# A change to a kernel

A Trainium2 kernel in Tile. Each change is traced through the code before it is run; then its result is given, and at the end why.

## The inputs

From the reference program:

~~~python
D_MODEL = 1024
BATCH = 1
SEQ = 1024
DEPTH = 2
DEC_BATCH = 8
DEC_SEQ = 4
PAST_LEN = 8192
PAGE_SIZE = 128
N_A_LAYERS = DEPTH // 2
N_B_LAYERS = DEPTH - N_A_LAYERS
GROUP_SIZE = 16
N_GROUPS = D_MODEL // GROUP_SIZE
STATE_N = 64
HEAD_DIM = 64
N_HEADS = D_MODEL // HEAD_DIM
N_KV_HEADS = 4
Q_PER_KV = N_HEADS // N_KV_HEADS
WINDOW = 128
D_FF = 4 * D_MODEL
EPS = 1e-6
DT_MIN = 1e-3
DT_MAX = 1e-1
F32 = jnp.float32
kernel_name = "yoco_s5_swa_sink_decoder_step"
_drawn_inputs = setup_inputs
def setup_inputs(seed: int = 0) -> dict:
    key = jax.random.key(seed)
    ks = jax.random.split(key, 32)
    def nrm(k, shape, scale):
        return jax.random.normal(k, shape, F32) * scale
    n_idx = jnp.arange(STATE_N, dtype=F32)
    a_shape = (N_A_LAYERS, N_GROUPS, STATE_N)
    return {
        "x_prompt": nrm(ks[0], (BATCH, SEQ, D_MODEL), 1.0),
        "x_sample": nrm(ks[1], (DEC_BATCH, DEC_SEQ, D_MODEL), 1.0),
        "state_ssm_re": nrm(ks[2], (N_A_LAYERS, DEC_BATCH, N_GROUPS, STATE_N), 0.5),
        "state_ssm_im": nrm(ks[3], (N_A_LAYERS, DEC_BATCH, N_GROUPS, STATE_N), 0.5),
        "cache_k": nrm(ks[4], (DEC_BATCH, WINDOW, N_KV_HEADS, HEAD_DIM), 1.0),
        "cache_v": nrm(ks[5], (DEC_BATCH, WINDOW, N_KV_HEADS, HEAD_DIM), 1.0),
        "norm_mix": 1.0 + nrm(ks[6], (DEPTH, D_MODEL), 0.02),
        "norm_ffn": 1.0 + nrm(ks[7], (DEPTH, D_MODEL), 0.02),
        "ssm_a_re": -0.5 + nrm(ks[8], a_shape, 0.01),
        "ssm_a_im": math.pi * n_idx + nrm(ks[9], a_shape, 0.01),
        "ssm_log_dt": jax.random.uniform(ks[10], (N_A_LAYERS, N_GROUPS), F32,
                                         minval=math.log(DT_MIN), maxval=math.log(DT_MAX)),
        "ssm_b_re": nrm(ks[11], (N_A_LAYERS, N_GROUPS, STATE_N, GROUP_SIZE), (2 * GROUP_SIZE) ** -0.5),
        "ssm_b_im": nrm(ks[12], (N_A_LAYERS, N_GROUPS, STATE_N, GROUP_SIZE), (2 * GROUP_SIZE) ** -0.5),
        "ssm_c_re": nrm(ks[13], (N_A_LAYERS, N_GROUPS, GROUP_SIZE, STATE_N), (2 * STATE_N) ** -0.5),
        "ssm_c_im": nrm(ks[14], (N_A_LAYERS, N_GROUPS, GROUP_SIZE, STATE_N), (2 * STATE_N) ** -0.5),
        "ssm_d": nrm(ks[15], (N_A_LAYERS, D_MODEL), 0.5),
        "ssm_w_glu": nrm(ks[16], (N_A_LAYERS, D_MODEL, 2 * D_MODEL), D_MODEL ** -0.5),
        "kv_norm": 1.0 + nrm(ks[17], (D_MODEL,), 0.02),
        "w_kv": nrm(ks[18], (D_MODEL, 2 * N_KV_HEADS * HEAD_DIM), D_MODEL ** -0.5),
        "k_norm": 1.0 + nrm(ks[19], (HEAD_DIM,), 0.02),
        "w_q": nrm(ks[20], (N_B_LAYERS, D_MODEL, N_HEADS * HEAD_DIM), D_MODEL ** -0.5),
        "q_norm": 1.0 + nrm(ks[21], (N_B_LAYERS, HEAD_DIM), 0.02),
        "attn_sinks": nrm(ks[22], (N_B_LAYERS, N_HEADS), 0.5),
        "w_o": nrm(ks[23], (N_B_LAYERS, N_HEADS * HEAD_DIM, D_MODEL), (N_HEADS * HEAD_DIM) ** -0.5),
        "w_up": nrm(ks[24], (DEPTH, D_MODEL, D_FF), D_MODEL ** -0.5),
        "w_down": nrm(ks[25], (DEPTH, D_FF, D_MODEL), D_FF ** -0.5),
    }
def setup_inputs(seed=0):
    import zlib
    import numpy as np
    out = dict(_drawn_inputs(seed))
    spreads = {}
    factors = {'ssm_a_re': 14.255, 'kv_norm': 2.865, 'k_norm': 2.827, 'q_norm': 8.0, 'attn_sinks': 8.0}
    for name, (base, spread) in spreads.items():
        noise = np.random.default_rng([zlib.crc32(name.encode()), seed]).standard_normal(out[name].shape)
        drawn = base * np.exp(spread * noise) if base else spread * noise
        out[name] = __import__('jax').numpy.asarray(drawn.astype(out[name].dtype))
    for name, factor in factors.items():
        out[name] = (out[name] * factor).astype(out[name].dtype)
    return out
~~~

## The kernel

This version passes the check below. Parts that the changes do not touch are left out, as marked.

~~~python
import math
from contextlib import ExitStack
import numpy as np
from concourse import mybir
import concourse.bass as bass
F=mybir.dt.float32; R=mybir.dt.float32r; I32=mybir.dt.int32
AF=mybir.ActivationFunctionType; OP=mybir.AluOpType
P=128; D=1024; NT=1056; NB=352; KT=8; DFF=4096; EPS=1e-6
G=64; LC=8; NCH=128
SLOT=2176
TOK=[128*j for j in range(8)]+[NT-P]
NEG=-1e30
SLOPES=[float(2.0**(-8.0*(h+1)/16)) for h in range(16)]
def host_consts():
# ... lines 15 to 28 left out
    c2=np.arange(32); kq,kb=3-c2//8,c2%8
# ... lines 30 to 37 left out
class Core:
    def __init__(self, ctx, tc, I, consts):
# ... lines 40 to 49 left out
        self.ident=self.cst[:,0:128]
        self.mask16=self.cst[:,128:144]
        self.selg=self.cst[0:2,144:272]
        self.bones=self.cst[:,272:274]; self.slopeS=self.cst[:,274:278]
        self.sink=self.sm(16); self.nsink=self.sm(16); self.sinkS=self.sm(4); self.nsinkS=self.sm(4)
        self.gqk=self.sm(2)
        self.gcol=g.tile([P,48],F,name="gcol")
# ... lines 57 to 65 left out
        self.rtok=self.sm(9)
        self.wi=0; self.wfree=None
    def psum(self, **tags):
        self.pools.close()
        self.pp={t:self.pools.enter_context(self.tc.tile_pool(name="ps_"+t,bufs=n,space=bass.MemoryType.PSUM,reuse_waits="tile")) for t,n in tags.items()}
    auxtag="aux"
    def bank(self, tag=None):
        tag=tag or self.auxtag
        return self.pp[tag].tile([P,512],F,name="b_"+tag,tag="b_"+tag)
    def slot(self, i, dt=F, shape=(P,SLOT)):
        return self.g.tile(list(shape),dt,name=f"S{i}",tag=f"S{i}")
    def wt(self, i, dt=F, shape=(P,1024)):
# ... lines 78 to 80 left out
    def new_rt(self):
        self.rt=self.g.tile([P,2464],F,name="rt",tag="rt")
        self.rbc=self.rt[:,0:NT]; self.tqa=self.rt[:,NT:2464]
        self.tq=[self.tqa[:,i*NB:(i+1)*NB] for i in range(4)]
# ... lines 85 to 90 left out
    def split(self, i, raw, gam=None, eng=None):
        nc=self.nc; kt,m=raw.shape[1],raw.shape[2]
        hi=self.wt(3+i,R,(P,kt,m)); lo=self.wt(6+i,R,(P,kt,m))
        if gam is None:
            nc.scalar.copy(hi,raw)
            (eng or nc.vector).tensor_tensor(lo,raw,hi.bitcast(F),op=OP.subtract)
        else:
            for k in range(kt):
                nc.scalar.mul(hi[:,k,:],raw[:,k,:],gam[:,k:k+1])
# ... lines 100 to 106 stand in the diff
            if j.get('w') is None: continue
            c=j.get('wid',lru[0]); lru.remove(c); lru.append(c); wid[i]=c
            at.setdefault(i-j.get('la',3),[]).append((0,i))
            at.setdefault(i-j.get('sa',2),[]).append((1,i))
        def loads(k):
            for o,i in at.get(k,[]):
                if o==0: raws[i]=self.load(wid[i],*jobs[i]['w'])
        def splits(k):
            for o,i in at.get(k,[]):
# ... lines 116 to 121 stand in the diff
            if 'pre' in j: j['pre']()
            if prev is not None: prev()
            splits(i)
            prev=j['mm'](ws.pop(i,None))
        if prev is not None: prev()
    def acc_tile(self):
        return [self.bank("acc") for _ in range(3)]
    late=()
    def mm_tile(self, ps, hi, lo, c0, X, start=True, stop=True, mid=None, kts=None):
        nc=self.nc; K=len(X)
        for k in (kts if kts is not None else range(K)):
            if self.late and k: self.late.pop(0)()
            if mid is not None: mid(k)
            x=X[k]
            for part,w in ((0,hi),(1,hi),(0,lo)):
                wk=w[:,k,c0:c0+P]
                for nb in range(3):
                    nc.tensor.matmul(ps[nb][:,:NB],wk,x[:,part,nb*NB:(nb+1)*NB],
                        start=start and k==0 and part==0 and w is hi, stop=stop and k==K-1 and w is lo)
# ... lines 141 to 143 left out
    def xsplit(self, x, i, gam=None):
        t=self.hl(i)
        for p in range(2): self.xpart(x,t,gam,p)
        return t
# ... lines 148 to 161 left out
    def rms_tok(self):
        nc=self.nc
        ps=self.bank()
        for j in range(9):
            nc.tensor.matmul(ps[:,j:j+1],self.acc[:,TOK[j]:TOK[j]+P],self.ones,start=True,stop=True)
        r=self.rtok
        nc.vector.tensor_scalar(r,ps[:,:9],1.0/D,EPS,op0=OP.mult,op1=OP.add)
        nc.gpsimd.tensor_tensor(r,r,self.mhalf[:,:9],op=OP.pow)
        return r
    def bcast_tok(self, r, dst):
        nc=self.nc
        for j0,n in ((0,4),(4,4),(8,1)):
            ps=self.bank()
            for j in range(j0,j0+n):
                nc.tensor.transpose(ps[:,(j-j0)*P:(j-j0+1)*P],r[:,j:j+1].to_broadcast([P,P]),self.ident)
# ... lines 177 to 183 stand in the diff
            def mm(w):
# ... lines 185 to 192 stand in the diff
                    for nb in range(3):
                        sl=slice(nb*NB,(nb+1)*NB)
                        t=self.tmp(); q=self.tmp()
                        nc.vector.scalar_tensor_tensor(t,ps[nb][:,:NB],0.0,self.rbc[:,sl],op0=OP.max,op1=OP.mult)
                        nc.scalar.square(s[:,0,sl],t)
                        nc.gpsimd.tensor_tensor(q,t,t,op=OP.mult)
                        nc.vector.tensor_tensor(s[:,1,sl],q,s[:,0,sl].bitcast(F),op=OP.subtract)
# ... lines 200 to 204 left out
        def down(e,mp):
            def mm(w):
# ... lines 207 to 218 left out
                else:
                    self.mm_tile(pss[0],w[0],w[1],0,Hs)
                    ev(0)
                    self.mm_tile(pss[1],w[0],w[1],P,Hs)
                if mp==3:
                    for k in range(4): free.append(hs.pop(4*e+k)[0])
                return lambda: ev(1)
            return dict(w=(w_down[e*512:(e+1)*512,mp*256:(mp+1)*256].rearrange("(k p) m -> p k m",p=P),4,256),mm=mm)
        for e in range(8):
# ... lines 228 to 234 stand in the diff
        mult,add,sub=OP.mult,OP.add,OP.subtract
        x_t=[s[:,0:2048].rearrange("p (r d) -> p r d",r=2) for s in S[9:13]]
        def pc(t,a,n): return t[:,a:a+n]
        v3=lambda ap,g: ap.rearrange("p (g n) -> p g n",g=g)
        E_=[pc(S[i],0,1024).rearrange("p (c g k) -> p c g k",c=2,g=4) for i in (0,1)]
        U_=[v3(pc(S[i],1024,1152),8) for i in (0,1)]
        PT_=[v3(pc(S[i],0,1024),8) for i in (2,3)]
        Q_=[pc(S[i],1024,1152).rearrange("p (c g t e) -> p c g t e",c=2,g=4,t=9) for i in (2,3)]
        T_=[v3(pc(S[i],0,1024),8) for i in (4,5)]
        H_=pc(S[4],1024,1096).rearrange("p (c g k) -> p c g k",c=2,g=4)
        dt0=pc(S[5],1024,576); dt1=pc(S[5],1600,576)
        S2=pc(S[6],0,1088).rearrange("p (c g k) -> p c g k",c=2,g=4)
        zy=v3(pc(S[6],1088,1088),8)
        Z_=pc(S[7],0,1024).rearrange("p (c g k) -> p c g k",c=2,g=4)
        zs=v3(pc(S[7],1024,512),4)
        Kd=[pc(S[7],1536+240*i,240) for i in (0,1)]
        pt0=pc(S[8],0,512); pt1=pc(S[8],512,512)
        P_=pc(S[8],1024,1024).rearrange("p (c g t e) -> p c g t e",c=2,g=4,t=8)
        xsb=[v3(W[4],8),v3(W[7],8)]; zt=v3(W[5],8); uf=W[8].rearrange("p (g r c) -> p g r c",g=8,r=8)
        xst=[v3(X[3][:,0:1024],8),v3(X[4][:,0:1024],8)]
        Bd=[W[2][:,256*i:256*i+256].rearrange("p (c g e) -> p c g e",c=2,g=4) for i in (0,1)]
        rt=self.rt; ac=self.accs
        Bg=pc(rt,0,1024).rearrange("p (c g e) -> p c g e",c=2,g=32)
        Cq=pc(rt,1024,1024).rearrange("p (c g e) -> p c g e",c=2,g=32)
        B16=pc(ac,0,1024).rearrange("p (c g e) -> p c g e",c=2,g=32)
        A8=pc(ac,1024,512).rearrange("p (c g e) -> p c g e",c=2,g=32)
        h0=pc(ac,1536,512).rearrange("p (c b g) -> p c b g",c=2,b=8)
        ex=self.ex
        ap9=pc(ex,0,576).rearrange("p (c g t) -> p c g t",c=2,g=32)
        Shi=pc(ex,576,512).rearrange("p (c b g) -> p c b g",c=2,b=8)
        Hf=pc(ex,1088,64).rearrange("p (c g) -> p c g",c=2)
        rho8=pc(ex,1152,32); rp=pc(ex,1184,8); Dg=pc(ex,1192,8); ssq=pc(ex,1200,9)
        dma=nc.sync.dma_start
        W0=W[0]
# ... lines 269 to 289 stand in the diff
                dma(hn[:,c,h,:],I[nm][0,4*h:4*h+4].rearrange("b (a g) n -> (b a) (g n)",g=2))
        sk=X[2][:,0:1024]
        dma(sk[0:16,0:512],self.C['sel'])
        dma(sk[0:16,512:513],I['attn_sinks'].rearrange("o h -> h o"))
        dma(sk[0:1,528:544],I['attn_sinks'])
# ... lines 295 to 374 stand in the diff
            eng.tensor_tensor(t[0],a[1],b[1],op=mult)
            eng.tensor_tensor(o[1],a[0],b[1],op=mult)
            eng.tensor_tensor(t[1],a[1],b[0],op=mult)
            eng.tensor_tensor(o[0],o[0],t[0],op=sub)
            eng.tensor_tensor(o[1],o[1],t[1],op=add)
        def grow(eng,tab,lo,n,seed,tw):
            t=[tw[i][:,0:32*n].rearrange("p (g e) -> p g e",g=32) for i in range(2)]
            cmul(eng,[tab[:,c,:,lo:lo+n] for c in range(2)],[tab[:,c,:,lo-n:lo] for c in range(2)],
                 [s.unsqueeze(2).to_broadcast([P,32,n]) for s in seed],t)
        vt=[pc(X[7],0,512),pc(X[7],512,512)]
        V.memset(ap9[:,0,:,0:1],1.0); V.memset(ap9[:,1,:,0:1],0.0)
        ab=[ap9[:,0,:,1],ap9[:,1,:,1]]
# ... lines 387 to 408 stand in the diff
        V.tensor_tensor(w4,w4,nr,op=sub)
        V.tensor_tensor(f[:,0,:],w2,w1,op=mult)
        V.tensor_tensor(f[:,1,:],w4,w1,op=mult)
        fg=pc(X[2],0,1024).rearrange("p (c g e) -> p c g e",c=2,g=32)
        for c in range(2):
            V.tensor_tensor(fg[:,c],pg.rearrange("p (g e) -> p g e",g=32),f[:,c,:].unsqueeze(2).to_broadcast([P,32,16]),op=mult)
# ... lines 415 to 447 stand in the diff
            E=E_[ft%2]
            cmul(PL,[E[:,c].rearrange("p g (t e) -> p g t e",e=16) for c in range(2)],[A8[:,c,gs,:].unsqueeze(3).to_broadcast(sh) for c in range(2)],
                 [B16[:,c,gs,:].unsqueeze(2).to_broadcast(sh) for c in range(2)],t)
        def s1_q(ft):
            gs=gsl(ft); sh9=[P,4,9,16]; Q=Q_[ft%2]
            t0=dt0.rearrange("p (g t e) -> p g t e",g=4,t=9); t1=dt1.rearrange("p (g t e) -> p g t e",g=4,t=9)
            a=[ap9[:,c,gs,:].unsqueeze(3).to_broadcast(sh9) for c in range(2)]
            q=[Cq[:,c,gs,:].unsqueeze(2).to_broadcast(sh9) for c in range(2)]
            V.tensor_tensor(Q[:,0],a[0],q[0],op=mult); V.tensor_tensor(t0,a[1],q[1],op=mult)
            V.tensor_tensor(Q[:,1],a[0],q[1],op=mult); V.tensor_tensor(t1,a[1],q[0],op=mult)
            V.tensor_tensor(Q[:,0],Q[:,0],t0,op=add)
            V.tensor_tensor(Q[:,1],Q[:,1],t1,op=sub)
        def s1_bd(ft):
            gs=gsl(ft); b=Bd[ft%2]
            for h in range(2):
                A.copy(b[64*h:64*h+64,:,:,16*h:16*h+16],Bg[64*h:64*h+64,:,gs,:])
        def s1_U(ft):
            U=U_[ft%2]
            for h in range(2):
                pb=self.bank()
                for i in range(4):
                    g=4*h+i
                    T.transpose(pb[:,i*128:i*128+128],uf[:,g,:,:],ident)
                A.copy(U[:,4*h:4*h+4,8:136],v3(pb,4))
            pb=self.bank(); p0=32*(ft%4)
# ... lines 473 to 484 stand in the diff
            Tt=T_[ft%2]; kv=kdd[ft].rearrange("(g c) x -> c g x",c=16)
            for r in range(8):
                dma(Tt[16*r:16*r+16,:,:],kv[:,:,16*r:16*r+128])
        def s1_PT(ft):
            PT=PT_[ft%2]
            for h in range(2):
                pb=self.bank()
                pv=pb.rearrange("p (a g c n) -> p a g c n",a=2,g=2,c=2)
                for a in range(2):
                    for c in range(2):
                        T.transpose(pv[:,a,:,c,:],P_[:,c,2*h+a,:,:],ident)
                A.copy(PT[:,4*h:4*h+4,:],v3(pb,4))
        def s2_S(ft):
            PT=PT_[ft%2]; U=U_[ft%2]
            bs=[self.bank() for _ in range(3)]
# ... lines 500 to 502 left out
            for c in range(2):
                for h in range(2):
                    A.copy(S2[64*h:64*h+64,c,0:3,:],v3(bs[h][64*c:64*c+64,0:408],3))
# ... lines 506 to 529 stand in the diff
                for i in range(2):
                    for h in range(2):
                        T.matmul(bs[h][:,i*136:i*136+136],Tt[:,gg[h][i],:],U[:,gg[h][i],0:136],start=True,stop=False)
                    for c in range(2):
                        for h in range(2):
                            hs=slice(64*h,64*h+64)
                            T.matmul(bs[h][:,i*136:i*136+136],Q[hs,c,2*b+i,1:9,:],H_[hs,c,2*b+i,0:136],start=False,stop=c==1)
# ... lines 537 to 548 left out
        def s3_zT(ft):
            for h in range(2):
                pb=self.bank()
                for i in range(4):
                    T.transpose(pb[:,i*128:i*128+128],zt[:,4*h+i,:],ident)
                A.copy(X[ft][:,0:1024].rearrange("p (k t) -> p t k",t=8)[:,4*h:4*h+4,:],v3(pb,4))
            pb=self.bank()
            for t in range(4):
# ... lines 557 to 607 stand in the diff
        def job(i):
            m=i//2; gate=i%2==0
# ... lines 610 to 617 stand in the diff
                    else:
                        if i==15: tail()
                        for nb in range(3):
                            t=self.tmp(); xn=self.nb(self.x[m],nb)
                            nc.vector.tensor_tensor(t,ps[nb][:,:NB],self.nb(self.rbc,nb),op=OP.mult)
                            nc.vector.tensor_tensor(xn,xn,t,op=OP.add)
# ... lines 624 to 629 left out
        return [job(i) for i in range(16)]
    def kvq(self, X, qs, vs, out):
        nc=self.nc; I=self.I; V=nc.vector; A=nc.scalar; T=nc.tensor; PL=nc.gpsimd
        gkv=self.gcol[:,24:32]; gq=self.gcol[:,32:40]
        self.kf=[self.acc,self.sqx]
        self.q=[None]*8; self.vw=self.ex2[:,0:256]
        sq=self.tqa[:,0:NT]
        self.scb=self.ex[:,64:1216].rearrange("p (j n) -> p j n",j=9)
        t18=self.sm(18); s18=self.sm(18)
        rb=self.rtok.unsqueeze(2).to_broadcast([P,9,2])
        pend=[]
        def norm(dst,g,sq):
            def ms():
                pb=self.bank()
                for j in range(9):
                    T.matmul(pb[:,2*j:2*j+2],sq[:,TOK[j]:TOK[j]+P],self.bones,start=True,stop=True)
# ... lines 646 to 667 left out
        def tile(dst,g,w,gam,first=False,last=False):
            def mm(wt):
                ps=self.acc_tile()
                def mid(k):
                    if first and k==7: self.rms_tok()
                    due(k)
                    if last and self.early and k: self.early.pop(0)()
                self.mm_tile(ps,wt[0],wt[1],0,X,mid=mid)
                def evac():
                    due(-1); due(-1)
                    for nb in range(3): A.copy(self.nb(dst(),nb),ps[nb][:,:NB])
                    t=self.sq7 if last else sq
                    A.square(t,dst())
                    pend.extend(norm(dst,g,t))
                return evac
            return dict(w=(w.rearrange("(k p) m -> p k m",p=P),8,P),mm=mm,gam=gam)
        vps=[]
        def vjob(h):
            def mm(wt):
                vps.append(wt)
                if h==0: return None
                ob=[]
# ... lines 690 to 717 left out
        jobs=[tile(lambda t=t: self.kf[t],self.gqk[:,1:2],I['w_kv'][:,128*t:128*t+128],gkv,first=t==0) for t in range(2)]
# ... lines 719 to 723 left out
    def attn(self, X, out, final):
        nc=self.nc; I=self.I; V=nc.vector; A=nc.scalar; T=nc.tensor; PL=nc.gpsimd
        mult,add,sub=OP.mult,OP.add,OP.subtract
        ident=self.ident; dma=nc.sync.dma_start
        Z=lambda:None
# ... lines 729 to 753 left out
        st=[[self.sm(4) for _ in range(4)] for _ in range(2)]
        sst=self.sm(8)
        def krow(v): return slice(64*(v%2),64*(v%2)+64)
        def build_k(v,p,eng=PL):
# ... lines 758 to 760 left out
        def build_q(v,hf,i,eng=PL):
# ... lines 762 to 767 left out
        live={}
# ... lines 769 to 848 left out
        def s_score(v):
# ... lines 850 to 855 left out
            mx,nm,den,rd=[sst[:,2*i:2*i+2] for i in range(4)]; sl=self.slopeS[:,v:v+1]
# ... lines 857 to 862 left out
        def s_soft(v):
            nm,den,rd=live['s']; S=Z.Ss
            for f in range(2):
                A.activation(S[:,f,:],S[:,f,:],AF.Exp,bias=nm[:,f:f+1],accum_out=den[:,f:f+1])
        def s_norm(v):
            nm,den,rd=live['s']; S=Z.Ss
# ... lines 869 to 871 left out
        def s_trans(v):
            S=Z.Ss; pb=self.bank("acc")
# ... lines 874 to 896 left out
        def early(i):
            if i==0: setup(); dma(Z.nd,self.C['nd']); w_load(0); build_k(0,0,V)
            if i==1: build_k(0,1,V)
            if i==2: build_q(0,0,0,V)
            if i==3: build_q(0,0,1,V)
            if i==4: build_bias(0)
            if i==6: scores(0,"acc"); soft(0)
        self.early=[lambda i=i: early(i) for i in range(7)]
# ... lines 905 to 918 left out
        def outs(n,last=False):
# ... lines 920 to 922 left out
        def adds():
            while pend: xadd(*pend.pop(0))
        def chunk(s):
            v,b=divmod(s,8)
            split_o(s)
            if b%2: todo.extend((v,b//2,m) for m in range(8))
# ... lines 929 to 942 stand in the diff
            outs(2)
            pv(s)
# ... lines 945 to 961 left out
            if s in (8,16):
                c,nm=(('k_s','cache_k'),('v_s','cache_v'))[s//8-1]
# ... lines 964 to 978 left out
        def tail(w):
# ... lines 980 to 988 left out
    def y_out(self, slots, y_p, y_s):
        nc=self.nc; self.late=[]; n=[0]; bufs=[]
        yp=y_p[0].rearrange("(b p) d -> p b d",p=P); ys=y_s.rearrange("b q d -> q b d")
        def part(m,i):
            c=slice(m*P,m*P+P)
            def go():
# ... lines 995 to 1001 left out
                else:
                    nc.tensor.transpose(pb[0:32,0:P],self.x[m][:,1024:1056],self.ident)
                    nc.scalar.copy(o[0:32,0:P],pb[0:32,0:P])
                    for q in range(4): nc.sync.dma_start(ys[3-q][:,c],o[8*q:8*q+8,0:P])
            return go
        def final(m):
            self.late.extend(part(m,i) for i in range(3))
        return final
# ... lines 1010 to 1026 stand in the diff
        jobs+=c.mlp(I['w_up'][0],I['w_down'][0],X,H,x1)
        jobs+=c.kvq(X1,H[:4],H[4],out)
        XS2=H[:4]+[XS[i] for i in (0,1,2,5)]; H2=[H[4]]+[XS[i] for i in (3,4,6,7)]
        X2=[None]*8
        def x2(m,a,b,p):
            if X2[m] is None: X2[m]=c.hl(XS2[m])
            c.xpart(c.x[m][:,a:b],X2[m][:,:,a:b],g[:,40+m:41+m],p)
        jobs+=c.attn(XS,out,x2)
# ... lines 1035 to 1041 stand in the diff
_OUTS=[('y_p',(1,1024,1024)),('y_s',(8,4,1024)),('re_p',(1,1,64,64)),('im_p',(1,1,64,64)),('k_p',(1,128,4,64)),('v_p',(1,128,4,64)),
       ('re_s',(1,8,64,64)),('im_s',(1,8,64,64)),('k_s',(8,128,4,64)),('v_s',(8,128,4,64))]
def kernel(**inputs):
# ... lines 1045 to 1048 left out
    arrays,I,C,out={},{},{},{}
    for name in _INS:
        a=np.ascontiguousarray(inputs[name])
        arrays[f"in_{name}_dram"]=a
        I[name]=nc.dram_tensor(f"in_{name}_dram",a.shape,mybir.dt.from_np(a.dtype),kind="ExternalInput").ap()
    for name,a in host_consts().items():
        arrays[f"const_{name}_dram"]=a
        C[name]=nc.dram_tensor(f"const_{name}_dram",a.shape,F,kind="ExternalInput").ap()
# ... lines 1057 to 1062 left out
~~~

## The check

Each version is built for the chip and then run in the instruction-level simulator with its race detector on. The run must end, and the outputs must be finite and agree with the reference within bounds. A version can fail by a data race, a semaphore race, a deadlock, NaN or inf, wrong values, a read of memory that it has not written, or a refusal by the build. The simulator fills memory that was never written with NaN and refuses most reads of bytes that still belong to an earlier tile. Tile gives a tile its slot at its first write; tiles of one tag take their slots in the order in which the code first writes them, while other ready work may be reordered; a deadlock over slots is found when the kernel is built.

## Change 1, to the kernel above

~~~diff
--- before.py
+++ after.py
@@ -100,7 +100,7 @@
             for k in range(kt):
                 nc.vector.scalar_tensor_tensor(lo[:,k,:],raw[:,k,:],gam[:,k:k+1],hi[:,k,:].bitcast(F),op0=OP.mult,op1=OP.subtract)
         return hi,lo
-    def run(self, jobs):
+    def prep(self, jobs):
         raws={}; ws={}; wid={}; lru=[0,1,2]
         at={}
         for i,j in enumerate(jobs):
@@ -116,6 +116,9 @@
                 if o==1: ws[i]=self.split(wid[i],raws.pop(i),jobs[i].get('gam'),jobs[i].get('eng'))
         for k in range(-3,0): loads(k)
         for k in range(-2,0): splits(k)
+        return jobs,ws,loads,splits
+    def run(self, st):
+        jobs,ws,loads,splits=st
         prev=None
         for i,j in enumerate(jobs):
             loads(i)
@@ -177,7 +180,7 @@
             if n>1: nc.scalar.copy(dst[:,j0*P:(j0+n)*P],ps)
             else: nc.scalar.copy(dst[:,1024:1056],ps[:,96:128])
     def mlp(self, w_up, w_down, X, H, final, first_mid=None):
-        nc=self.nc; jobs=[]
+        nc=self.nc; jobs=[]; kr=2 if first_mid else 1
         hs={}; first=[]
         free=list(H)
         def up(i):
@@ -185,8 +188,8 @@
                 ps=self.acc_tile()
                 def mid(k):
                     if i==0 and first_mid: first_mid(k)
-                    if i==1 and k==1: self.rms_tok()
-                    if i==1 and k==4: self.bcast_tok(self.rtok,self.rbc)
+                    if i==1 and k==kr: self.rms_tok()
+                    if i==1 and k==kr+3: self.bcast_tok(self.rtok,self.rbc)
                 self.mm_tile(ps,w[0],w[1],0,X,mid=mid)
                 def evac():
                     c=free.pop(0); s=self.hl(c); hs[i]=(c,s)
@@ -228,7 +231,7 @@
             for i in range(4*e+(1 if e else 0),min(4*e+5,32)): jobs.append(up(i))
             for mp in range(4): jobs.append(down(e,mp))
         return jobs
-    def ssm(self, out_p, out_s):
+    def ssm(self, out_p, out_s, early):
         nc=self.nc; I=self.I; V=nc.vector; A=nc.scalar; PL=nc.gpsimd; T=nc.tensor
         self.psum(aux=8)
         S=self.Ss=[self.slot(i) for i in range(13)]; W=[self.wt(i) for i in range(9)]; X=self.x; ident=self.ident
@@ -269,21 +272,21 @@
         dma(W0[0:32,256:258],I['ssm_log_dt'].rearrange("o (a b) -> (o a) b",b=2))
         dma(W0[0:32,0:128],I['ssm_a_re'].rearrange("o (a b) n -> (o a) (b n)",b=2))
         dma(W0[0:32,128:256],I['ssm_a_im'].rearrange("o (a b) n -> (o a) (b n)",b=2))
+        nat=[S[k][0:32,0:2048] for k in range(4)]
+        for c,nm in ((0,'ssm_b_re'),(1,'ssm_b_im')):
+            dma(nat[c],I[nm].rearrange("o (a b) n c -> (o a) (b n c)",b=2))
+        g2=W[1][0:2,0:512]
+        dma(g2.rearrange("b (a c) -> b a c",c=16),I['norm_mix'][0:1,:].rearrange("o (a b c) -> (o b) a c",b=2,c=16))
+        xs=S[4][0:32,0:1024]; us=S[4][0:32,1024:2048]
+        for q in range(4): dma(xs[8*q:8*q+8,:],I['x_sample'][:,3-q,:])
+        for c,nm in ((0,'ssm_c_re'),(1,'ssm_c_im')):
+            for b in range(2):
+                dma(nat[2+c].rearrange("p (e b n) -> p e b n",e=16,b=2)[:,:,b,:],I[nm][0].rearrange("(a b) c n -> a b c n",b=2)[:,b])
         gr=W0[0:48,512:640]
         for i,a in enumerate([I['norm_mix'][0:1,:],I['ssm_d'],I['norm_ffn'][0:1,:],I['kv_norm'].unsqueeze(0),I['norm_mix'][1:2,:],I['norm_ffn'][1:2,:]]):
             dma(gr[8*i:8*i+8,:],a.rearrange("o (k p) -> (o k) p",p=P))
-        xs=S[4][0:32,0:1024]; us=S[4][0:32,1024:2048]
-        for q in range(4): dma(xs[8*q:8*q+8,:],I['x_sample'][:,3-q,:])
         xp=I['x_prompt'][0].rearrange("(k j) d -> k j d",j=8)
-        g2=W[1][0:2,0:512]
-        dma(g2.rearrange("b (a c) -> b a c",c=16),I['norm_mix'][0:1,:].rearrange("o (a b c) -> (o b) a c",b=2,c=16))
-        nat=[S[k][0:32,0:2048] for k in range(4)]
-        for c,nm in ((0,'ssm_b_re'),(1,'ssm_b_im')):
-            dma(nat[c],I[nm].rearrange("o (a b) n c -> (o a) (b n c)",b=2))
-        for r in range(8): nc.scalar.dma_start(x_t[r//2][:,r%2,:],xp[:,7-r,:])
-        for c,nm in ((0,'ssm_c_re'),(1,'ssm_c_im')):
-            for b in range(2):
-                dma(nat[2+c].rearrange("p (e b n) -> p e b n",e=16,b=2)[:,:,b,:],I[nm][0].rearrange("(a b) c n -> a b c n",b=2)[:,b])
+        for r in range(8): dma(x_t[r//2][:,r%2,:],xp[:,7-r,:])
         hn=W[1][:,512:1024].rearrange("p (c h n) -> p c h n",c=2,h=2)
         for c,nm in ((0,'state_ssm_re'),(1,'state_ssm_im')):
             for h in range(2):
@@ -295,80 +298,83 @@
         for h in range(2):
             dma(self.gqk[64*h:64*h+64,0:1],I['q_norm'].rearrange("o d -> d o"))
             dma(self.gqk[64*h:64*h+64,1:2],I['k_norm'].unsqueeze(1))
-        A.activation(X[1][0:32,0:1024],xs,AF.Square,accum_out=ssq[0:32,8:9])
-        V.tensor_scalar(ssq[0:32,8:9],ssq[0:32,8:9],1.0/D,EPS,op0=mult,op1=add)
-        PL.tensor_tensor(ssq[0:32,8:9],ssq[0:32,8:9],self.mhalf[0:32,0:1],op=OP.pow)
-        V.tensor_scalar(us,xs,ssq[0:32,8:9],None,op0=mult)
+        for t in xst: PL.memset(t,0.0)
+        for tab in (B16,A8):
+            PL.memset(tab[:,0,:,0:1],1.0); PL.memset(tab[:,1,:,0:1],0.0)
+        for b in Bd: PL.memset(b,0.0)
+        for b in Kd: PL.memset(b[:,0:112],0.0)
         usd=self.dp.tile([32,1024],F,name="usd")
-        dma(usd,us)
-        for t in xst: PL.memset(t,0.0)
-        for ft in range(8):
-            for h in range(2):
-                p0=32*(ft%4)+8*h
-                dma(xst[ft//4][p0:p0+8,4-4*h:8-4*h,:],usd[:,ft*128:ft*128+128].rearrange("(q b) d -> b q d",b=8))
+        def samples():
+            A.activation(X[1][0:32,0:1024],xs,AF.Square,accum_out=ssq[0:32,8:9])
+            V.tensor_scalar(ssq[0:32,8:9],ssq[0:32,8:9],1.0/D,EPS,op0=mult,op1=add)
+            PL.tensor_tensor(ssq[0:32,8:9],ssq[0:32,8:9],self.mhalf[0:32,0:1],op=OP.pow)
+            V.tensor_scalar(us,xs,ssq[0:32,8:9],None,op0=mult)
+            nc.scalar.dma_start(usd,us)
+            for ft in range(8):
+                for h in range(2):
+                    p0=32*(ft%4)+8*h
+                    nc.scalar.dma_start(xst[ft//4][p0:p0+8,4-4*h:8-4*h,:],usd[:,ft*128:ft*128+128].rearrange("(q b) d -> b q d",b=8))
         ldb=W0[0:32,288:416]
         V.tensor_copy(ldb.rearrange("p (b n) -> p b n",b=2),W0[0:32,256:258].unsqueeze(2).to_broadcast([32,2,64]))
         pb=self.bank()
         T.transpose(pb[:,64:96],ldb,ident[:32,:32])
         T.transpose(pb[:,0:32],W0[0:32,0:128],ident[:32,:32])
         T.transpose(pb[:,32:64],W0[0:32,128:256],ident[:32,:32])
-        T.transpose(pb[:,128:176],gr,ident[:48,:48])
         pr=W[3]
         are=pc(pr,0,32); aim=pc(pr,32,32); ldt=pc(pr,64,32); dt=pc(pr,96,32)
         V.tensor_copy(pr[:,0:96],pb[:,0:96])
-        A.copy(self.gcol,pb[:,128:176])
-        pg=self.bank()
-        T.matmul(pg,self.selg,g2,start=True,stop=True)
-        pk=self.bank()
-        V.memset(sk[0:1,544:672],1.0)
-        T.matmul(pk[:,0:16],sk[0:1,544:672],sk[0:1,528:544],start=True,stop=True)
-        for v in range(4):
-            T.matmul(pk[:,16+v:17+v],sk[0:16,128*v:128*v+128],sk[0:16,512:513],start=True,stop=True)
         psB=[self.bank() for _ in range(2)]
         for c in range(2):
             for e in range(16):
                 T.transpose(psB[c][:,e*32:(e+1)*32],nat[c][:,e::16],ident[:32,:32])
+        pg=self.bank()
+        T.matmul(pg,self.selg,g2,start=True,stop=True)
         MAG=12582912.0
         def vexp(dst,src,n,t):
             k=t[:,0:n]; r=t[:,n:2*n]; q=t[:,2*n:3*n]; kf=t[:,3*n:4*n]; ki=kf.bitcast(I32)
-            V.tensor_scalar(r,src,88.0,-87.0,op0=OP.min,op1=OP.max)
-            V.tensor_scalar(k,r,1.4426950408889634,MAG,op0=mult,op1=add)
-            V.tensor_scalar(k,k,MAG,None,op0=sub)
-            V.scalar_tensor_tensor(r,k,-0.693359375,r,op0=mult,op1=add)
-            V.scalar_tensor_tensor(r,k,2.12194440e-4,r,op0=mult,op1=add)
-            V.tensor_scalar(k,k,127.0,None,op0=add)
-            V.tensor_copy(ki,k)
-            V.tensor_scalar(ki,ki,23,None,op0=OP.logical_shift_left)
             cf=[1/5040.,1/720.,1/120.,1/24.,1/6.,0.5,1.0]
-            V.tensor_scalar(q,r,cf[0],None,op0=mult)
-            for c in cf[1:]: V.scalar_tensor_tensor(q,q,c,r,op0=add,op1=mult)
-            V.scalar_tensor_tensor(dst,q,1.0,kf,op0=add,op1=mult)
-        vexp(dt,ldt,32,X[5])
-        A.copy(self.sink,pk[:,0:16]); A.mul(self.nsink,pk[:,0:16],-1.0)
-        A.copy(self.sinkS,pk[:,16:20]); A.mul(self.nsinkS,pk[:,16:20],-1.0)
-        A.mul(self.gqk[:,0:1],self.gqk[:,0:1],0.125)
+            stt=V.scalar_tensor_tensor; ts=V.tensor_scalar
+            return [lambda: ts(r,src,88.0,-87.0,op0=OP.min,op1=OP.max),
+                lambda: ts(k,r,1.4426950408889634,MAG,op0=mult,op1=add),
+                lambda: ts(k,k,MAG,None,op0=sub),
+                lambda: stt(r,k,-0.693359375,r,op0=mult,op1=add),
+                lambda: stt(r,k,2.12194440e-4,r,op0=mult,op1=add),
+                lambda: ts(k,k,127.0,None,op0=add),
+                lambda: ts(q,r,cf[0],None,op0=mult),
+                lambda: V.tensor_copy(ki,k)]+[lambda c=c: stt(q,q,c,r,op0=add,op1=mult) for c in cf[1:2]]+[
+                lambda: ts(ki,ki,23,None,op0=OP.logical_shift_left)]+[lambda c=c: stt(q,q,c,r,op0=add,op1=mult) for c in cf[2:]]+[
+                lambda: stt(dst,q,1.0,kf,op0=add,op1=mult)]
+        for o in vexp(dt,ldt,32,X[5]): o()
         thf=pc(pr,128,256); th=thf.rearrange("p (j g) -> p j g",j=8); xx=pc(pr,384,64); mg=pc(pr,448,64)
         V.tensor_tensor(th[:,0,:],dt,aim,op=mult)
         V.tensor_tensor(xx[:,0:32],dt,are,op=mult)
-        V.tensor_scalar(th[:,1,:],th[:,0,:],8.0,None,op0=mult)
-        V.tensor_scalar(th[:,2,:],th[:,0,:],16.0,None,op0=mult)
-        V.tensor_scalar(th[:,3:5,:],th[:,1:3,:],4.0,None,op0=mult)
-        V.tensor_scalar(th[:,5:8,:],th[:,2:5,:],8.0,None,op0=mult)
         kk=pc(X[6],0,256); rr=pc(X[6],256,256); ra=pc(X[6],512,256)
-        V.tensor_scalar(kk,thf,1.0/(2*math.pi),MAG,op0=mult,op1=add)
-        V.tensor_scalar(kk,kk,MAG,None,op0=sub)
         c1=6.28125; c2=0.00193500518798828125; c3=2*math.pi-c1-c2
-        for c,src in ((c1,thf),(c2,rr),(c3,rr)):
-            V.scalar_tensor_tensor(rr,kk,-c,src,op0=mult,op1=add)
-        V.tensor_scalar(rr,rr,3.1415925,-3.1415925,op0=OP.min,op1=OP.max)
-        V.scalar_tensor_tensor(ra,rr,-1.0,rr,op0=mult,op1=OP.max)
+        ts,stt=V.tensor_scalar,V.scalar_tensor_tensor
+        w1,w2,w3,w4,nr=[pc(pr,576+32*i,32) for i in range(5)]
+        A1=[lambda: ts(th[:,1,:],th[:,0,:],8.0,None,op0=mult),
+            lambda: ts(th[:,2,:],th[:,0,:],16.0,None,op0=mult),
+            lambda: ts(th[:,3:5,:],th[:,1:3,:],4.0,None,op0=mult),
+            lambda: ts(th[:,5:8,:],th[:,2:5,:],8.0,None,op0=mult),
+            lambda: ts(kk,thf,1.0/(2*math.pi),MAG,op0=mult,op1=add),
+            lambda: ts(kk,kk,MAG,None,op0=sub)]
+        A1+=[lambda c=c,src=src: stt(rr,kk,-c,src,op0=mult,op1=add) for c,src in ((c1,thf),(c2,rr),(c3,rr))]
+        A1+=[lambda: ts(rr,rr,3.1415925,-3.1415925,op0=OP.min,op1=OP.max),
+            lambda: stt(ra,rr,-1.0,rr,op0=mult,op1=OP.max),
+            lambda: V.tensor_tensor(w1,are,are,op=mult),
+            lambda: V.tensor_tensor(w2,aim,aim,op=mult),
+            lambda: V.tensor_tensor(w1,w1,w2,op=add),
+            lambda: V.reciprocal(w1,w1)]
+        A2=[lambda: ts(xx[:,32:64],xx[:,0:32],8.0,None,op0=mult)]+vexp(mg,xx,64,X[5])
+        while A1 or A2:
+            for l in (A1,A2):
+                if l: l.pop(0)()
         sn=pc(W[6],0,256).rearrange("p (j g) -> p j g",j=8); cn=pc(W[6],256,256).rearrange("p (j g) -> p j g",j=8)
         A.activation(pc(W[6],0,256),rr,AF.Sin)
         A.activation(pc(W[6],256,256),ra,AF.Sin,scale=-1.0,bias=self.halfpi)
+        samples()
         for r in range(8):
             A.activation(X[0][:,0:1024],x_t[r//2][:,r%2,:],AF.Square,accum_out=ssq[:,r:r+1])
-        V.tensor_scalar(xx[:,32:64],xx[:,0:32],8.0,None,op0=mult)
-        vexp(mg,xx,64,X[5])
         V.tensor_copy(rho8,mg[:,32:64])
         def cmul(eng,o,a,b,t):
             eng.tensor_tensor(o[0],a[0],b[0],op=mult)
@@ -387,22 +393,14 @@
         V.tensor_tensor(ab[0],mg[:,0:32],cn[:,0,:],op=mult)
         V.tensor_tensor(ab[1],mg[:,0:32],sn[:,0,:],op=mult)
         sd=lambda j:[cn[:,j,:],sn[:,j,:]]
-        for tab in (B16,A8):
-            PL.memset(tab[:,0,:,0:1],1.0); PL.memset(tab[:,1,:,0:1],0.0)
         for c,src in ((0,cn),(1,sn)):
             PL.tensor_copy(B16[:,c,:,1],src[:,1,:]); PL.tensor_copy(A8[:,c,:,1],src[:,5,:])
         pt=[pt0,pt1]
         for lo,j in ((2,2),(4,3),(8,4)): grow(PL,B16,lo,lo,sd(j),pt)
-        for lo,j in ((2,6),(4,7)): grow(PL,A8,lo,lo,sd(j),pt)
         f=pc(pr,512,64).rearrange("p (c g) -> p c g",c=2)
-        w1,w2,w3,w4,nr=[pc(pr,576+32*i,32) for i in range(5)]
-        V.tensor_tensor(w1,are,are,op=mult)
-        V.tensor_tensor(w2,aim,aim,op=mult)
-        V.tensor_tensor(w1,w1,w2,op=add)
         V.tensor_scalar(nr,ab[0],-1.0,None,op0=add)
-        V.reciprocal(w1,w1)
+        V.tensor_tensor(w3,ab[1],aim,op=mult)
         V.tensor_tensor(w2,nr,are,op=mult)
-        V.tensor_tensor(w3,ab[1],aim,op=mult)
         V.tensor_tensor(w4,ab[1],are,op=mult)
         V.tensor_tensor(nr,nr,aim,op=mult)
         V.tensor_tensor(w2,w2,w3,op=add)
@@ -415,33 +413,44 @@
         vb=[t.rearrange("p (g e) -> p g e",g=32) for t in vt]
         cmul(V,[Bg[:,0],Bg[:,1]],[fg[:,0],fg[:,1]],[b.rearrange("p (e g) -> p g e",e=16) for b in psB],vb)
         for lo,n,s in ((2,1,1),(3,2,2),(5,4,4)): grow(V,ap9,lo,n,[ap9[:,c,:,s] for c in range(2)],vt)
-        V.tensor_tensor(Dg,self.gcol[:,0:8],self.gcol[:,8:16],op=mult)
         V.tensor_scalar(rp,ssq[:,0:8],1.0/D,EPS,op0=mult,op1=add)
         PL.tensor_tensor(rp,rp,self.mhalf[:,0:8],op=OP.pow)
+        for lo,j in ((2,6),(4,7)): grow(PL,A8,lo,lo,sd(j),pt)
         psC=[self.bank() for _ in range(2)]
         for c in range(2):
             for e in range(16):
                 T.transpose(psC[c][:,e*32:(e+1)*32],nat[2+c][:,e*128:e*128+128],ident[:32,:32])
             A.activation(Cq[:,c].rearrange("p g e -> p e g"),psC[c].rearrange("p (e g) -> p e g",e=16),AF.Copy,scale=1.0-2.0*c)
         pb=self.bank()
-        for c in range(2):
-            for h in range(2):
-                T.transpose(pb[:,(2*c+h)*128:(2*c+h+1)*128],hn[:,c,h,:],ident)
-        A.copy(pc(ac,1536,512),pb)
+        T.transpose(pb[:,0:48],gr,ident[:48,:48])
+        A.copy(self.gcol,pb[:,0:48])
         for i in range(2):
             A.copy(xsb[i].rearrange("p g (r c) -> p g r c",r=8),xst[i].rearrange("p r (g c) -> p g r c",g=8))
-        for b in Bd: PL.memset(b,0.0)
-        for b in Kd: PL.memset(b[:,0:112],0.0)
         PL.memset(H_[:,:,:,8:9],0.0)
+        def prelude2():
+            pk=self.bank()
+            V.memset(sk[0:1,544:672],1.0)
+            T.matmul(pk[:,0:16],sk[0:1,544:672],sk[0:1,528:544],start=True,stop=True)
+            for v in range(4):
+                T.matmul(pk[:,16+v:17+v],sk[0:16,128*v:128*v+128],sk[0:16,512:513],start=True,stop=True)
+            A.copy(self.sink,pk[:,0:16]); A.mul(self.nsink,pk[:,0:16],-1.0)
+            A.copy(self.sinkS,pk[:,16:20]); A.mul(self.nsinkS,pk[:,16:20],-1.0)
+            A.mul(self.gqk[:,0:1],self.gqk[:,0:1],0.125)
+            V.tensor_tensor(Dg,self.gcol[:,0:8],self.gcol[:,8:16],op=mult)
+            pb=self.bank()
+            for c in range(2):
+                for h in range(2):
+                    T.transpose(pb[:,(2*c+h)*128:(2*c+h+1)*128],hn[:,c,h,:],ident)
+            A.copy(pc(ac,1536,512),pb)
         kdd=self.dp.tile([8,P,240],F,name="kdd")
         sh=[P,4,8,16]
         def gsl(ft): return slice(4*ft,4*ft+4)
         def s1_u(ft):
             for r in range(8):
                 A.mul(uf[:,:,r,:],x_t[r//2][:,r%2,ft*128:ft*128+128].rearrange("p (g c) -> p g c",g=8),rp[:,r:r+1])
-        def s1_p(ft):
-            gs=gsl(ft); t=[a.rearrange("p (g t e) -> p g t e",g=4,t=8) for a in pt]
-            cmul(PL,[P_[:,0],P_[:,1]],[ap9[:,c,gs,0:8].unsqueeze(3).to_broadcast(sh) for c in range(2)],
+        def s1_p(ft,eng=PL,t=None):
+            gs=gsl(ft); t=[a[:,0:512].rearrange("p (g t e) -> p g t e",g=4,t=8) for a in t or pt]
+            cmul(eng,[P_[:,0],P_[:,1]],[ap9[:,c,gs,0:8].unsqueeze(3).to_broadcast(sh) for c in range(2)],
                  [Bg[:,c,gs,:].unsqueeze(2).to_broadcast(sh) for c in range(2)],t)
         def s1_e(ft):
             gs=gsl(ft); t=[a.rearrange("p (g t e) -> p g t e",g=4,t=8) for a in pt]
@@ -473,12 +482,14 @@
             for g in range(8):
                 T.transpose(pb[:,g*16:g*16+16],xsb[ft//4][p0:p0+16,g,:],ident[p0:p0+16,p0:p0+16])
             A.copy(U.rearrange("p g (a b) -> p g a b",b=8)[:,:,0:18:17,:],pb[:,0:128].rearrange("p (g a b) -> p g a b",g=8,a=2))
+        kb={}
         def s1_K(ft):
-            pb=self.bank(); Q=Q_[ft%2]
+            pb=kb[ft]=self.bank(); Q=Q_[ft%2]
             for gp in range(4):
                 for c in range(2):
                     T.matmul(pb[32*gp:32*gp+32,0:128],Bd[ft%2][:,c,gp,:],Q[:,c,gp,0:8,:],start=c==0,stop=c==1)
-            k=Kd[ft%2]
+        def s1_K2(ft):
+            pb=kb.pop(ft); k=Kd[ft%2]
             V.scalar_tensor_tensor(k[:,112:128],self.mask16,Dg[:,ft:ft+1],pb[:,0:16],op0=mult,op1=add)
             V.tensor_copy(k[:,128:240],pb[:,16:128])
             dma(kdd[ft],k)
@@ -506,24 +517,26 @@
             for c in range(2):
                 for h in range(2):
                     A.copy(S2[64*h:64*h+64,c,3,:],bs[2][64*c:64*c+64,136*h:136*h+136])
-        def s2_rot(ft):
+            A.copy(Shi[:,:,:,gsl(ft)].rearrange("p c b g -> p c g b"),S2[:,:,:,128:136])
+        def s2_rot(ft,part):
             E=E_[ft%2]; Er,Ei=E[:,0],E[:,1]
             t0=dt0[:,0:512].rearrange("p (g k) -> p g k",g=4); t1=dt1[:,0:512].rearrange("p (g k) -> p g k",g=4)
             Sr,Si=S2[:,0,:,0:128],S2[:,1,:,0:128]
+            if part:
+                for c in range(2):
+                    for gp in range(4):
+                        V.tensor_tensor_scan(S2[:,c,gp,0:128],rho8[:,4*ft+gp:4*ft+gp+1].to_broadcast([P,128]),Z_[:,c,gp,:],0.0,mult,add)
+                cmul(V,[H_[:,c,:,9:137] for c in range(2)],[Sr,Si],[Er,Ei],[t0,t1])
+                return
             V.tensor_tensor(Z_[:,0],Sr,Er,op=mult); V.tensor_tensor(t0,Si,Ei,op=mult)
             V.tensor_tensor(Z_[:,1],Si,Er,op=mult); V.tensor_tensor(t1,Sr,Ei,op=mult)
             V.tensor_tensor(Z_[:,0],Z_[:,0],t0,op=add)
             V.tensor_tensor(Z_[:,1],Z_[:,1],t1,op=sub)
+        def s2_h(ft):
             for c in range(2):
-                PL.tensor_copy(H_[:,c,:,0:8],h0[:,c,:,gsl(ft)].rearrange("p b g -> p g b"))
-            PL.tensor_copy(Shi[:,:,:,gsl(ft)].rearrange("p c b g -> p c g b"),S2[:,:,:,128:136])
-            for c in range(2):
-                for gp in range(4):
-                    V.tensor_tensor_scan(S2[:,c,gp,0:128],rho8[:,4*ft+gp:4*ft+gp+1].to_broadcast([P,128]),Z_[:,c,gp,:],0.0,mult,add)
-            cmul(V,[H_[:,c,:,9:137] for c in range(2)],[Sr,Si],[Er,Ei],[t0,t1])
-            PL.tensor_copy(Hf[:,:,gsl(ft)],H_[:,:,:,136])
-        yb={}
+                A.copy(H_[:,c,:,0:8],h0[:,c,:,gsl(ft)].rearrange("p b g -> p g b"))
         def s3_y(ft):
+            A.copy(Hf[:,:,gsl(ft)],H_[:,:,:,136])
             Tt=T_[ft%2]; U=U_[ft%2]; Q=Q_[ft%2]
             for b in range(2):
                 gg=[(4*b,4*b+2),(4*b+1,4*b+3)]; bs=[self.bank(),self.bank()]
@@ -557,51 +570,63 @@
                 T.transpose(pb[:,(3-t)*8:(3-t)*8+8],zs[0:8,t,:],ident[0:8,0:8])
             A.copy(X[ft][:,1024:1056],pb[:,0:32])
         ok=lambda i: 0<=i<8
-        for i in range(-2,8):
+        zl=self.zs=[]
+        def split_z(n):
+            for k in range(len(zl),n): zl.append(self.xsplit(X[k],self.ZO[k]))
+        s1_p(0,V,[dt0,dt1]); s1_u(0); s1_bd(0); s1_q(0); s1_U(0); s1_PT(0); s1_e(0); s1_p(1)
+        prelude2()
+        for i in range(-1,8):
             if ok(i+1): s2_S(i+1)
-            if ok(i+2): s1_p(i+2); s1_u(i+2)
+            if ok(i+2): s1_u(i+2)
             if ok(i): s3_y(i)
-            if ok(i+1): s1_bd(i+1); s1_q(i+1); s1_K(i+1)
+            if ok(i+1):
+                s1_K(i+1); s2_rot(i+1,0); s1_K2(i+1); s2_h(i+1); s2_rot(i+1,1)
+            if ok(i+2): s1_bd(i+2); s1_q(i+2); s1_PT(i+2)
+            if i==7: early()
             if ok(i): s3_zt(i)
             if ok(i+2): s1_U(i+2)
-            if ok(i+1): s2_rot(i+1)
             if ok(i): s3_zT(i)
-            if ok(i+2): s1_PT(i+2); s1_e(i+2)
+            if i==6: split_z(1)
+            if i==7: split_z(3)
+            if ok(i+2): s1_e(i+2)
+            if ok(i+3): s1_p(i+3)
+        split_z(8)
         sf=pc(S[7],0,512).rearrange("p (c b g) -> p c b g",c=2,b=8)
         t=[pc(S[7],512+256*i,256).rearrange("p (b g) -> p b g",b=8) for i in range(2)]
         a4=[ap9[:,c,:,4].unsqueeze(1).to_broadcast([P,8,32]) for c in range(2)]
         cmul(PL,[sf[:,0],sf[:,1]],a4,[h0[:,0],h0[:,1]],t)
         PL.tensor_tensor(sf,sf,Shi,op=add)
         ob=pc(S[7],1024,640)
-        pb=self.bank()
-        for c in range(2):
-            for h in range(2):
-                T.transpose(pb[:,(2*c+h)*128:(2*c+h)*128+128],sf[:,c,4*h:4*h+4,:],ident)
-        A.copy(ob[:,0:512],pb)
-        pb=self.bank()
-        T.transpose(pb[0:64,0:128],Hf,ident)
-        A.copy(ob[0:64,512:640],pb[0:64,0:128])
-        for c in range(2):
-            for h in range(2):
-                dma(out_s[c][0,4*h:4*h+4].rearrange("b (a g) n -> (b a) (g n)",g=2),ob[:,(2*c+h)*128:(2*c+h)*128+128])
-            dma(out_p[c].rearrange("o b (a g) n -> (o b a) (g n)",g=2),ob[32*c:32*c+32,512:640])
+        def states():
+            pb=self.bank()
+            for c in range(2):
+                for h in range(2):
+                    T.transpose(pb[:,(2*c+h)*128:(2*c+h)*128+128],sf[:,c,4*h:4*h+4,:],ident)
+            A.copy(ob[:,0:512],pb)
+            pb=self.bank()
+            T.transpose(pb[0:64,0:128],Hf,ident)
+            A.copy(ob[0:64,512:640],pb[0:64,0:128])
+            for c in range(2):
+                for h in range(2):
+                    dma(out_s[c][0,4*h:4*h+4].rearrange("b (a g) n -> (b a) (g n)",g=2),ob[:,(2*c+h)*128:(2*c+h)*128+128])
+                dma(out_p[c].rearrange("o b (a g) n -> (o b a) (g n)",g=2),ob[32*c:32*c+32,512:640])
+        return states
     ZO=[8,0,2,1,3,5,4,6]
-    def glu(self, w, final, tail):
-        nc=self.nc; S=self.Ss; I=self.I
-        zs=[]
-        x_t=[s[:,0:2048].rearrange("p (r d) -> p r d",r=2) for s in S[9:13]]
+    def glu(self, w, final, tail, states):
+        nc=self.nc; I=self.I
         xs=self.ex[0:32,0:1024]
         def pre():
             for q in range(4): nc.sync.dma_start(xs[8*q:8*q+8,:],I['x_sample'][:,3-q,:])
-            zs.extend(self.xsplit(self.x[k],self.ZO[k]) for k in range(8))
-        def resid(m):
+        def resid(m,h):
+            x_t=[s[:,0:2048].rearrange("p (r d) -> p r d",r=2) for s in self.Ss[9:13]]
             c=slice(m*P,m*P+P)
-            for h in range(2):
+            if h<2:
                 pb=self.bank()
                 for i in range(4):
                     r=7-(4*h+i)
                     nc.tensor.transpose(pb[:,i*P:i*P+P],x_t[r//2][:,r%2,c],self.ident)
                 nc.scalar.copy(self.x[m][:,0:1024].rearrange("p (k t) -> p t k",t=8)[:,4*h:4*h+4,:],pb.rearrange("p (t k) -> p t k",t=4))
+                return
             pb=self.bank()
             nc.tensor.transpose(pb[:,0:32],xs[:,c],self.ident[:32,:32])
             nc.scalar.copy(self.x[m][:,1024:1056],pb[:,0:32])
@@ -610,8 +635,9 @@
             def mm(wt):
                 ps=self.acc_tile()
                 def mid(k):
-                    if i<4 and k in (5,7): resid(2*i+(k==7))
-                self.mm_tile(ps,wt[0],wt[1],0,zs,mid=mid)
+                    if i==0 and k==1: states()
+                    if 0<i<5 and k>1: resid(2*i-2+(k-2)//3,(k-2)%3)
+                self.mm_tile(ps,wt[0],wt[1],0,self.zs,mid=mid)
                 def evac():
                     if gate:
                         for nb in range(3): nc.scalar.activation(self.nb(self.rbc,nb),ps[nb][:,:NB],AF.Sigmoid)
@@ -929,14 +955,14 @@
         def step(s):
             v,b=divmod(s,8)
             adds()
-            if s>28:
-                for m in range(4): final(4*((s+1)%2)+m,256*((s-29)//2),256*((s-29)//2)+256,1)
             if s+1<32: scores(s+1)
             if b==1 and v: wts[v,0]=self.split(0,raws[0],eng=PL)
             if b%2: outs(1)
             trans(s)
             adds()
             copy_p(s)
+            if s>28:
+                for m in range(4): final(4*((s+1)%2)+m,256*((s-29)//2),256*((s-29)//2)+256,1)
             i=b if v else b-1
             if i==5: s_norm(v)
             if s+1<32: soft(s+1)
@@ -1010,17 +1036,15 @@
 def yoco_kernel(tc, I, C, out):
     with ExitStack() as ctx:
         c=Core(ctx,tc,I,C)
-        c.ssm([out['re_p'],out['im_p']],[out['re_s'],out['im_s']])
-        c.psum(acc=6,aux=2); c.new_rt()
+        g=c.gcol; st=[]
         XS=[7,9,10,11,12,8,0,2]; H=[1,3,5,4,6]
-        g=c.gcol
         X=[None]*8
         def x0(m):
             c.xsq(c.x[m],m==0)
             if m<5 or m==7: X[m]=c.xsplit(c.x[m],XS[m],g[:,16+m:17+m])
         def tail():
             for m in (5,6): X[m]=c.xsplit(c.x[m],XS[m],g[:,16+m:17+m])
-        jobs=c.glu(I['ssm_w_glu'][0],x0,tail)
+        jobs=c.glu(I['ssm_w_glu'][0],x0,tail,lambda: st[1]())
         X1=[None]*8
         def x1(m):
             X1[m]=c.xsplit(c.x[m],XS[m]); c.xsq(c.x[m],m==0)
@@ -1035,7 +1059,10 @@
         def sq(m): c.xsq(c.x[m],m==0,c.rbc if m%2 else c.sqx)
         up=c.mlp(I['w_up'][1],I['w_down'][1],X2,H2,c.y_out(XS2[:4],out['y_p'],out['y_s']),sq)
         up[0].update(wid=2,la=2,sa=1,pre=lambda: c.psum(acc=6,aux=2),eng=c.nc.gpsimd); up[1].update(wid=0,sa=1); up[2].update(wid=1)
-        c.run(jobs+up)
+        st.append(None); states=c.ssm([out['re_p'],out['im_p']],[out['re_s'],out['im_s']],lambda: st.__setitem__(0,c.prep(jobs+up)))
+        st.append(states)
+        c.psum(acc=6,aux=2); c.new_rt()
+        c.run(st[0])
         while c.late: c.late.pop(0)()
 _INS=['x_prompt','x_sample','state_ssm_re','state_ssm_im','cache_k','cache_v','norm_mix','norm_ffn','ssm_a_re','ssm_a_im','ssm_log_dt',
       'ssm_b_re','ssm_b_im','ssm_c_re','ssm_c_im','ssm_d','ssm_w_glu','kv_norm','w_kv','k_norm','w_q','q_norm','attn_sinks','w_o','w_up','w_down']
~~~

### Trace

1. Inventory, in diff order.
- `run` is split into `prep` (loads and splits for negative indices, tags of `wt`) and `run(st)`.
- `mlp`: `kr` shifts `rms_tok`/`bcast_tok` to k==1/4 or 2/5.
- `ssm` gains `early`. Input DMAs are reordered, and the `x_t` loads go to the sync queue.
- Memsets of `xst`, `B16`, `A8`, `Bd`, `Kd` move up. The sample norm becomes `samples()`, with DMAs on the scalar queue.
- The `gr` transpose moves late. The `pk` matmuls and the `hn` transposes move into `prelude2`.
- `vexp` returns closures, interleaved as A1/A2.
- `s1_p` takes an engine and temporaries. `s1_K` is split, with its bank held in `kb`. `s2_rot` is split, `s2_h` is new, and the copies of `Shi` and `Hf` move to ScalarE.
- The pipeline loop is rewritten. `split_z` writes S slots 8,0,2,... in the loop, and `states()` is deferred into glu job 0.
- `resid(m,h)` is spread over jobs 1 to 4.
- `final` moves inside `step`.
- `yoco_kernel` builds all jobs before `c.ssm`, then calls `c.psum` and `c.new_rt()`, then `c.run(st[0])`.

2. `prep` at i==7. Jobs 0, 1, 2 get wid 0, 1, 2. The loads write wt 0, 1, 2, and the splits of jobs 0 and 1 write wt 3, 6 and 4, 7. Are the old W handles read afterwards? W0 is last read by the `gr` transpose, and W[1] by `hn` in `prelude2`. `Bd` in W[2] is last read by `s1_K(7)` at i=6. `pr` (W[3]) ends with the multiplies into `fg`, and `sn/cn` (W[6]) with the `A8` grow. `xsb` in W[4] and W[7] ends with `s1_U(7)` at i=5. `zt` is W[5] and is still live, but wt 5 and wt 8 are written only by job 2's split, at index 0 of `run`. These tags are in order.

3. `split_z`. At i=6, `split_z(1)` takes S8, which holds `pt0`, `pt1` and `P_`. The last `s1_p(7)` is at i=4, and `s1_PT(7)` and `s1_e(7)` are at i=5, so S8 is finished. At i=7, `split_z(3)` takes S0 and S2 after `s3_y(7)`, which uses odd parity (U in S1, Q in S3). X[0], X[1] and X[2] are complete by then. This ordering holds.

4. Pipeline trips. Before the loop come `s1_p(0)`, `s1_PT(0)`, `s1_e(0)` and `s1_p(1)`. Trip -1: `s2_S(0)`, `s1_u(1)`, K(0), rotation, then `s1_bd/q/PT(1)`, `s1_U(1)`, `s1_e(1)`, `s1_p(2)`. `P_` is consumed by PT(1) before p(2). A middle trip, i=3: S(4), u(5), y(3), K(4), Q(5) into Q_[1]. Q_[1] was read by y(3) just before, so the write follows the read. Both `s1_p(0)` temporaries `dt0` and `dt1` are 576 wide and are cut to 512. Legal.

5. `vexp` interleave. `k` is converted into `ki` (aliasing `kf`) before the shift, and the final op reads `kf` after it. A1 uses X[6] and `pr`; A2 uses X[5] and `xx[:,32:64]`, written by its own first op. `w1,w2` at 576.. do not overlap `mg` at 448..511. Correct.

6. `prelude2` and `sk`. Is `sk` still intact? `sk=X[2][:,0:1024]` receives `sel`, the sink column at 512 and the sink row at 528:544. Later `fg=pc(X[2],0,1024)` is written for both c by `V.tensor_tensor(fg[:,c],pg...`, which covers columns 0..1023 on all partitions. Only after that does `prelude2()` run `T.matmul(pk[:,0:16],sk[0:1,544:672],sk[0:1,528:544]...)`. Formerly those reads preceded `fg`. The memset restores only 544:672. So `self.sink` receives finite values of norm times f instead of the sinks (scale 4). If the program runs, attention gets wrong sinks, most visible on early tokens. This is a value fault.

7. `states()` deferred. `Hf` is ex[1088:1152]; `pre` overwrites ex[0:32,0:1024] only. `Shi` and `ap9` are read by the Pool ops before `pre` in code order. `sf` and `ob` are in S7, which is retaken by `x0(0)` after job 1. Fine.

8. `resid` over jobs 1..4. Job 4 handles m=6 and 7, reading S9..S12 through `self.Ss`. The evacuation of job 3 comes before job 4's `mm`. If it calls `x0(1)`, that asks for S9 first. The call's lines are left out. Even so, the transposes of `resid(6,..)` do not read `X[1]`. No cycle is shown.

9. Job construction before `c.new_rt()`. Which attributes are read eagerly? `glu` and `mlp` read `self.rbc` inside closures. `kvq`, however, executes `sq=self.tqa[:,0:NT]` in its body. Formerly `c.new_rt()` had run before `jobs+=c.kvq(...)`, so `sq` was a view of the new rt tile. Now `kvq` is called before `ssm`, so `sq` is a view of whatever rt tile existed at construction. `ssm` reads `self.rt`, so a tile was made in `__init__`; its line is left out, but `new_rt` is the printed maker of `rt` and `tqa`, with tag "rt".

10. Follow that view. Old tile A: `Bg` and `Cq` are written in `ssm`, and `sq` is written by `A.square(t,dst())` in the kvq evacuation, then read by the `ms` matmuls with `sq[:,TOK[j]:...]`. New tile B: its first write is the glu gate `nc.scalar.activation(self.nb(self.rbc,nb),...,AF.Sigmoid)`. A is released only after all its accessors, the kvq ones included. If the tag has one slot, B waits for kvq. kvq needs X1, made by the mlp from x, made by glu with B's `rbc`. That closes a cycle, on every schedule: sigmoid waits for release of A, which waits for kvq, which waits for sigmoid.

11. Does the tag have one slot? The bufs of `g` are left out. S takes 13*8704=113152 bytes, wt 9*4096=36864, x 8*4224=33792, one rt 9856: 193664 in all before acc, ex, ex2 and the rest. The renewal by `new_rt` and the single `S{i}` tags fit one slot each; doubling every tag would not fit in about 208 KiB.

12. Ranking. The slot cycle on "rt" is met at build, before any value exists. The overwritten `sk` would give wrong sinks if the build went through. The forecast is a deadlock found when the kernel is built, with wrong values as the alternative if the first rt tile does not share that slot.

Verdict before the run: it deadlocks (chance of passing: 3 in 100).

### Result

The version deadlocked.

~~~text
DeadlockException: Deadlock detected!
Tile rt_2046 (needed by I-2149, InstActivation from kernel.py::643) is waiting for a slot of tag 'rt' (without tag= or offset=, a tile's tag is its name) of pool 'g' (bufs=1); all of that tag's slots are held by rt_77.
Tile W0_2382 (needed by I-2383, InstDMACopy from kernel.py::89) is waiting for a slot of tag 'W0' (without tag= or offset=, a tile's tag is its name) of pool 'g' (bufs=1); all of that tag's slots are held by W0_2047.
Tile b_aux_2207 (needed by I-2208, InstMatmult from kernel.py::631) is waiting for a slot of tag 'b_aux' (without tag= or offset=, a tile's tag is its name) of pool 'ps_aux' (bufs=2); all of that tag's slots are held by b_aux_2177, b_aux_2192.
If the tiles on a line above must be live at the same time, raise bufs= for their tag or give some of them another tag.
  line 1086, in kernel: with _tile.TileContext(nc) as tc:
~~~

## Trying a fix

Steps 9 to 11 found this: rt_77 is old tile A, rt_2046 is B, I-2149 the first sigmoid, bufs=1 the lone slot. W0_2382 and b_aux_2207 queue behind it. Keeping one rt tile from `ssm` through `kvq` also covers eager views in left-out lines. Step 6's overwrite is mended too.

~~~diff
--- before.py
+++ after.py
@@ -408,5 +408,5 @@
         V.tensor_tensor(f[:,0,:],w2,w1,op=mult)
         V.tensor_tensor(f[:,1,:],w4,w1,op=mult)
-        fg=pc(X[2],0,1024).rearrange("p (c g e) -> p c g e",c=2,g=32)
+        fg=pc(X[6],0,1024).rearrange("p (c g e) -> p c g e",c=2,g=32)
         for c in range(2):
             V.tensor_tensor(fg[:,c],pg.rearrange("p (g e) -> p g e",g=32),f[:,c,:].unsqueeze(2).to_broadcast([P,32,16]),op=mult)
@@ -637,5 +637,5 @@
                 def mid(k):
                     if i==0 and k==1: states()
-                    if 0<i<5 and k>1: resid(2*i-2+(k-2)//3,(k-2)%3)
+                    if i<4 and k>1: resid(2*i+(k-2)//3,(k-2)%3)
                 self.mm_tile(ps,wt[0],wt[1],0,self.zs,mid=mid)
                 def evac():
@@ -1062,5 +1062,5 @@
         st.append(None); states=c.ssm([out['re_p'],out['im_p']],[out['re_s'],out['im_s']],lambda: st.__setitem__(0,c.prep(jobs+up)))
         st.append(states)
-        c.psum(acc=6,aux=2); c.new_rt()
+        c.psum(acc=6,aux=2)
         c.run(st[0])
         while c.late: c.late.pop(0)()
~~~

With no second rt tile between them, byte dependences order ssm and sigmoid. X[6] is free once both Sin calls have read it, so sk survives until prelude2. Resid's 24 parts now fit jobs 0 to 3, before x0(1) likely takes S9; in job 4 a waiting ScalarE split could have held back the copies that free both aux banks. The main risk is a further fault in left-out lines or the moved final calls. Chance of passing: 77 in 100.

The patched version passed the check.

The run confirms that with one `rt` tile from `ssm` through `kvq` the build finishes and the values pass; it was not run on a chip. The patch cures the fault for the check. It gives up the second `rt` tile and the spread of `resid` over jobs 1 to 4. The three hunks were tested only together, and the `resid` hunk rests on a guess at left-out lines. `sq=self.tqa[:,0:NT]` still binds early, so a renewal put back after it would bring the cycle back.

## Why change 1 failed

A tile's slot is freed only after every access of it, accesses written after the next tile of the tag included; the message shows the later tile waiting on that. Before the change `c.new_rt()` ran between `c.ssm` and the building of the jobs, so the view that `kvq` takes in its body named the new tile, and the old one ended with `ssm`.

On a chip. The build stops while the instructions are being ordered, so no program exists and nothing reaches a chip.

The trace in hindsight. The forecast of a deadlock was right. Steps 9 and 10 decided it. Step 11 inferred the slot count from a space sum, because the line was left out; its recount holds at 193664 bytes, and the message confirms the single slot.

Step 2 is false in "wt 5 and wt 8 are written only by job 2's split": that is the first split to write them; later jobs with wid 2, such as job 5, write them too.

Step 6's write of `fg` over `sk` stands in the code, but no run reached its wrong values; the patched version moves `fg` to X[6]. Step 8 rested on left-out lines, and the message names no S9 tile. The patched version ends `resid` at job 3, so whether job 4 would have deadlocked stays open.

To carry over. When job construction moves ahead of a call that renews a tile, list every view taken in the builder's body rather than inside its closures, and check which tile each then names. A late access to the old tile holds its only slot.
